# A change to a kernel

A Trainium2 kernel in Tile. Each change is traced through the code before it is run; then its result is given, and at the end why.

## The inputs

From the reference program:

~~~python
D_MODEL = 1024
BATCH = 1
SEQ = 256
DEPTH = 2
N_EVEN = (DEPTH + 1) // 2
N_ODD = DEPTH // 2
NSA_HEADS = 8
NSA_KV_HEADS = 2
NSA_GROUP = NSA_HEADS // NSA_KV_HEADS
NSA_HEAD_DIM = 64
CMP_BLOCK = 32
CMP_STRIDE = 16
SLC_BLOCK = 64
SLC_TOP_N = 16
SLC_LOCAL = 2
WINDOW = 512
Q_BLOCK = 128
FORCED_SCORE = 1e6
GDN_HEADS = 4
GDN_HEAD_DIM = 128
GDN_CONV = 4
GDN_CHUNK = 64
POOL_SIZES = (2, 4, 8, 16)
POOL_GROUP = D_MODEL // 4
D_FF = 2816
N_EXPERTS = 8
TOP_K = 2
D_FF_EXPERT = 3584
ROPE_THETA = 10000.0
LN_EPS = 1e-5
NORM_EPS = 1e-6
DN_ALPHA = (2 * DEPTH) ** 0.25
DN_BETA = (8 * DEPTH) ** -0.25
NSA_Q = NSA_HEADS * NSA_HEAD_DIM
NSA_KV = NSA_KV_HEADS * NSA_HEAD_DIM
NSA_GATES = 3 * NSA_HEADS
GDN_W = GDN_HEADS * GDN_HEAD_DIM
IN_SPLITS = (NSA_Q,) + (NSA_KV,) * 6 + (NSA_GATES,) + (GDN_W,) * 4 + (GDN_HEADS, GDN_HEADS)
D_IN = sum(IN_SPLITS)
D_MIX = NSA_Q + GDN_W
kernel_name = "hybrid_nsa_gdn_pool_moe"
F32 = jnp.float32
~~~

The reference program's inputs, by name, type and shape:

~~~text
x: float32 [1, 256, 1024]
ev_w_in: float32 [1, 1024, 3360]
ev_cmp_pe_k: float32 [1, 32, 64]
ev_cmp_w_k: float32 [1, 32, 64, 64]
ev_cmp_pe_v: float32 [1, 32, 64]
ev_cmp_w_v: float32 [1, 32, 64, 64]
ev_conv_w: float32 [1, 4, 1536]
ev_a_log: float32 [1, 4]
ev_dt_bias: float32 [1, 4]
ev_gdn_norm: float32 [1, 128]
ev_w_out: float32 [1, 1024, 1024]
ev_ln1_g: float32 [1, 1024]
ev_ln1_b: float32 [1, 1024]
ev_ffn_wg: float32 [1, 1024, 2816]
ev_ffn_wu: float32 [1, 1024, 2816]
ev_ffn_wd: float32 [1, 2816, 1024]
ev_ln2_g: float32 [1, 1024]
ev_ln2_b: float32 [1, 1024]
od_pool_w: float32 [1, 4, 256, 256]
od_pool_scale: float32 [1, 1024]
od_ln1_g: float32 [1, 1024]
od_ln1_b: float32 [1, 1024]
od_router_w: float32 [1, 1024, 8]
od_exp_wg: float32 [1, 8, 1024, 3584]
od_exp_wu: float32 [1, 8, 1024, 3584]
od_exp_wd: float32 [1, 8, 3584, 1024]
od_ln2_g: float32 [1, 1024]
od_ln2_b: float32 [1, 1024]
~~~

## The kernel

This version passes the check below. Parts that the changes do not touch are left out, as marked.

~~~python
import math
from contextlib import ExitStack, contextmanager
from types import SimpleNamespace
import numpy as np
import concourse.bass as bass
import concourse.tile as tile
from concourse import mybir
from concourse._compat import with_exitstack
F32 = mybir.dt.float32
F32R = mybir.dt.float32r
I32 = mybir.dt.int32
BF16 = mybir.dt.bfloat16
AF = mybir.ActivationFunctionType
OP = mybir.AluOpType
AX = mybir.AxisListType
PSUM = bass.MemoryType.PSUM
P = 128
S = 256
TT = S // P
D = 1024
KT = D // P
NH, NKV, HD = 8, 2, 64
NCMP, CSTRIDE = 15, 16
GH = 4
CH = 64
DFF = 2816
NE = 8
DFE = 3584
ALPHA = 4.0 ** 0.25
LN_EPS = 1e-5
NORM_EPS = 1e-6
RSQRT_SEED = 0x5F3759DF - (1 << 22) - (1 << 31)
BIG = 1e30
POOL_SIZES = (2, 4, 8, 16)
STG = 2048
HALF = STG // 2
FIRST = 600000
C = 96
ROUNDS = -(-S // C)
def _constants():
# ... lines 41 to 43 left out
    same = (col // CH) == (row // CH)
# ... lines 45 to 51 left out
    def table(pos):
        ang = (pos.astype(np.float32)[:, None] * inv[None, :]).astype(np.float32).astype(np.float64)
        c, s = np.cos(ang), np.sin(ang)
        return np.concatenate([c, c], 1), np.concatenate([-s, s], 1)
# ... lines 56 to 74 left out
    for b in (2, 4, 8, 16, 32):
        m = np.arange(HD) // b
        lv.append(((col // (2 * b)) == m[None, :]) & ((col // b) % 2 == 1))
    parts["lx"] = np.concatenate(lv, 1) * 1.0
    offs, mats, o = {}, [], 0
    for k, v in parts.items():
        offs[k] = (o, v.shape[1])
        o += v.shape[1]
        mats.append(np.broadcast_to(v, (P, v.shape[1])))
    consts = np.ascontiguousarray(np.concatenate(mats, 1).astype(np.float32))
    t = np.arange(S)
# ... lines 86 to 92 left out
CONSTS, OFFS, BANDS = _constants()
@with_exitstack
def hybrid_kernel(ctx, tc, consts, bands, x, ev_w_in, ev_cmp_pe_k, ev_cmp_w_k, ev_cmp_pe_v, ev_cmp_w_v, ev_conv_w,
                  ev_a_log, ev_dt_bias, ev_gdn_norm, ev_w_out, ev_ln1_g, ev_ln1_b, ev_ffn_wg, ev_ffn_wu,
                  ev_ffn_wd, ev_ln2_g, ev_ln2_b, od_pool_w, od_pool_scale, od_ln1_g, od_ln1_b, od_router_w,
                  od_exp_wg, od_exp_wu, od_exp_wd, od_ln2_g, od_ln2_b, out):
    nc = tc.nc
    V, A, T, DMA = nc.vector, nc.scalar, nc.tensor, nc.sync
    persist = ctx.enter_context(tc.tile_pool(name="persist", bufs=1))
    wpool = ctx.enter_context(tc.tile_pool(name="wpool", bufs=4))
    stage_a = ctx.enter_context(tc.tile_pool(name="stage_a", bufs=4))
    ps_tp = ctx.enter_context(tc.tile_pool(name="ps_tp", bufs=2, space=PSUM))
    gone = [0]
    @contextmanager
    def urgent(offset):
        with tc.high_priority(offset - gone[0]):
            first = tc.cur_priority
            yield
            gone[0] += tc.cur_priority - first
    stages = [(stage_a, 4)]
    ring = []
    def stage_tile():
        if not ring:
            for pool, n in stages:
                ring.extend([pool] * n)
        return ring.pop(0).tile([P, STG], F32, name="stg", tag="stg")
    def halves(t, b):
        return r3(t[:, :HALF], b), r3(t[:, HALF:], b)
    def bank(name, pool=None):
        return (pool or ps_mm).tile([P, 512], F32, name=name, tag="bank")
    def r3(ap, b):
        return ap.rearrange("p (a b) -> p a b", b=b)
    def wchunk(loads, b, after=None):
        st = stage_tile()
        width = sum(n for _, n in loads)
        o = 0
        a = None
        for src, n in loads:
            assert src.shape[0] == P
            k = src.shape[1]
            assert n == src.shape[2]
            a = k
            DMA.dma_start(out=r3(st[:, :k * b], b)[:, :, o:o + n], in_=src)
            o += n
        assert o == b
        parts = []
        step = max(1, a // 2) if a * b > HALF else a
        for a0 in range(0, a, step):
            n = step * b
            wh = wpool.tile([P, HALF], F32R, name="wh", tag="wh")
            wl = wpool.tile([P, HALF], F32R, name="wl", tag="wl", bufs=4)
            src = st[:, a0 * b:a0 * b + n]
            with tc.high_priority(100000):
                split(wh[:, :n], wl[:, :n], src, after)
            h3, l3 = r3(wh[:, :n], b), r3(wl[:, :n], b)
            parts += [(h3[:, i], l3[:, i]) for i in range(step)]
        return parts
    def split(hi, lo, src, after=None):
        if after is None:
            A.copy(out=hi, in_=src)
        else:
            A.activation(hi, src, AF.Copy, scale=after)
        V.tensor_tensor(out=lo, in0=src, in1=hi.bitcast(F32), op=OP.subtract)
    def mm3(acc, lh, ll, rh, rl, first, last):
        T.matmul(acc, lhsT=ll, rhs=rh, start=first, stop=False)
        T.matmul(acc, lhsT=lh, rhs=rl, start=False, stop=False)
        T.matmul(acc, lhsT=lh, rhs=rh, start=False, stop=last)
    def krows(w):
        return w.rearrange("(k p) n -> p k n", p=P)
    def bcast_rows(v, n):
        return bass.AP(tensor=v.tensor, offset=v.offset, ap=[[0, P], [1, n]])
    def rsqrt(pool, v, scale, eps, shape, tag):
        t = pool.tile(shape, F32, name=tag + "t", tag=tag + "t")
        y = pool.tile(shape, F32, name=tag + "y", tag=tag + "y")
        z = pool.tile(shape, F32, name=tag + "z", tag=tag + "z")
        V.tensor_scalar(t, v, 0.5 * scale, 0.5 * eps, op0=OP.mult, op1=OP.add)
        V.tensor_scalar(y.bitcast(I32), t.bitcast(I32), -0.5, float(RSQRT_SEED), op0=OP.mult, op1=OP.add)
        for _ in range(3):
            if shape[1] == 1:
                V.scalar_tensor_tensor(z, y, y, t, op0=OP.mult, op1=OP.mult)
            else:
                V.tensor_tensor(out=z, in0=y, in1=y, op=OP.mult)
                V.tensor_tensor(out=z, in0=z, in1=t, op=OP.mult)
            V.scalar_tensor_tensor(y, z, -1.5, y, op0=OP.add, op1=OP.mult)
        return y
    def residual_norm(pool, t, accs, g, b, tmp, alpha=ALPHA, y=None, sums=None, mid=None, then=None):
        r = xt[:, t, :] if y is None else y
        sm_ = pool.tile([P, 2], F32, name="lnsm", tag="lnsm") if sums is None else sums
        if sums is None:
            for nb in range(2):
                xs_ = r[:, nb * 512:(nb + 1) * 512]
                V.scalar_tensor_tensor(xs_, xs_, alpha, accs[nb], op0=OP.mult, op1=OP.add, accum_out=sm_[:, nb:nb + 1])
        V.tensor_scalar(sm_[:, 0:1], sm_[:, 0:1], sm_[:, 1:2], -1.0 / D, op0=OP.add, op1=OP.mult)
        junk = pool.tile([P, D], BF16, name="lnjk", tag="lnjk", bufs=1)
        vs = pool.tile([P, 1], F32, name="lnvs", tag="lnvs")
        A.activation(junk, r, AF.Square, bias=sm_[:, 0:1], accum_out=vs)
        V.scalar_tensor_tensor(tmp, r, sm_[:, 0:1], g, op0=OP.add, op1=OP.mult)
        if mid is not None:
            mid()
        rstd = rsqrt(pool, vs, 1.0 / D, LN_EPS, [P, 1], "lnr")
        if then is not None:
            then(rstd)
        for nb in range(2):
            hs_ = slice(nb * 512, (nb + 1) * 512)
            V.scalar_tensor_tensor(r[:, hs_], tmp[:, hs_], rstd, b[:, hs_], op0=OP.mult, op1=OP.add)
        return rstd
    def load_pair(v1, v2, t=None):
        t = stage_tile() if t is None else t
        DMA.dma_start(out=t[:, :D], in_=bcast_rows(v1, D))
        DMA.dma_start(out=t[:, D:], in_=bcast_rows(v2, D))
        return t[:, :D], t[:, D:]
    def load_vec(pool, v, tag, n=D):
        t = pool.tile([P, n], F32, name=tag, tag=tag)
        DMA.dma_start(out=t, in_=bcast_rows(v, n))
        return t
    NCON, NKEEP = consts.shape[1], OFFS["rc"][0]
    keep = persist.tile([P, NKEEP], F32, name="keep")
    DMA.dma_start(out=keep[:, :P], in_=consts[:, :P])
    xt = persist.tile([P, TT, D], F32, name="xt")
    xv = x[0].rearrange("(t p) d -> p t d", p=P)
    for t in range(TT):
        DMA.dma_start(out=xt[:, t, :], in_=xv[:, t, :])
    def cst(name, rows=P):
        o, n = OFFS[name]
        return keep[:rows, o:o + n] if o < NKEEP else con[:rows, o - NKEEP:o - NKEEP + n]
    ident = cst("ident")
    def transpose_x(src, hi, lo, t, f32=None):
        for g in range(KT // 4):
            tp = bank("xtp", ps_tp)
            for j in range(4):
                k = 4 * g + j
                T.transpose(tp[:, j * P:(j + 1) * P], src[:, k * P:(k + 1) * P], ident)
            v = r3(tp, P)
            sl = (slice(None), slice(4 * g, 4 * g + 4), slice(t * P, (t + 1) * P))
            if f32 is not None:
                A.copy(out=f32[:, 4 * g:4 * g + 4, :], in_=v)
            else:
                split(hi[sl], lo[sl], v)
    front = ExitStack()
    fps = ExitStack()
    ps_mm = fps.enter_context(tc.tile_pool(name="ps_fm", bufs=3, space=PSUM))
    ps_g = fps.enter_context(tc.tile_pool(name="ps_g", bufs=3, space=PSUM))
    fp = front.enter_context(tc.tile_pool(name="front", bufs=1, side="right"))
    fw = front.enter_context(tc.tile_pool(name="fwork", bufs=2, side="right"))
    con = fp.tile([P, NCON - NKEEP], F32, name="con")
    xh = fp.tile([P, KT, S], F32R, name="xh")
    xl = fp.tile([P, KT, S], F32R, name="xl")
    w_in = krows(ev_w_in[0])
    for t in range(TT):
        transpose_x(xt[:, t, :], xh, xl, t)
    gatew = wchunk([(w_in[:, :, 1280:1304], 24), (w_in[:, :, 3352:3360], 8)], 32)
    cwr = fp.tile([48, P], F32, name="cwr")
    DMA.dma_start(out=cwr, in_=ev_conv_w[0].rearrange("j (b p) -> (j b) p", p=P))
    dtb = load_vec(fp, ev_dt_bias[0], "dtb", GH)
    alog = load_vec(fp, ev_a_log[0], "alog", GH)
    kw = [wchunk([(w_in[:, :, 1816:2072], 256)], 256)]
    DMA.dma_start(out=con, in_=consts[:, NKEEP:])
    kw.append(wchunk([(w_in[:, :, 2072:2328], 256)], 256))
    gnorm = load_vec(fp, ev_gdn_norm[0], "gnorm", P)
    DMA.dma_start(out=keep[:, P:], in_=consts[:, P:NKEEP])
    pek = fp.tile([16, 2, P], F32, name="pek")
    DMA.dma_start(out=pek[:, 0], in_=ev_cmp_pe_k[0].rearrange("(a b) d -> a (b d)", b=2))
    DMA.dma_start(out=pek[:, 1], in_=ev_cmp_pe_v[0].rearrange("(a b) d -> a (b d)", b=2))
    tp = bank("cwt", ps_tp)
    T.transpose(tp[:, :48], cwr, cst("ident", 48)[:, :48])
    cw = fp.tile([P, 48], F32, name="cw")
    A.copy(out=cw, in_=tp[:, :48])
    h4 = [P, GH, P]
    sm = [P, TT, GH]
    def col4(ap):
        return ap[:, :, None].to_broadcast(h4)
    def row4(ap):
        return ap[:, None, :].to_broadcast(h4)
    def gt(name, t):
        return fp.tile(h4, F32, name=f"{name}{t}", tag=f"{name}{t}")
    def conv_proj(kind, loaded=None):
        ys = fp.tile([P, GH, S], F32, name="ys%d" % kind)
        for c in range(2):
            c0 = 1304 + kind * 512 + c * 256
            wc = loaded[c] if loaded else wchunk([(w_in[:, :, c0:c0 + 256], 256)], 256)
            for b in range(2):
                h = 2 * c + b
                bi = kind * 4 + h
                acc = bank("accg")[:, :S]
                for k in range(KT):
                    mm3(acc, wc[k][0][:, b * P:(b + 1) * P], wc[k][1][:, b * P:(b + 1) * P], xh[:, k, :], xl[:, k, :],
                        k == 0, k == KT - 1)
                y = ys[:, h, :]
                with tc.high_priority(100):
                    A.activation(y, acc, AF.Copy, scale=cw[:, 36 + bi:37 + bi])
                    for j, s in ((2, 1), (1, 2), (0, 3)):
                        V.scalar_tensor_tensor(y[:, s:], acc[:, :S - s], cw[:, j * 12 + bi:j * 12 + bi + 1], y[:, s:],
                                               op0=OP.mult, op1=OP.add)
        A.activation(ys, ys, AF.Silu)
        return ys
    tok, gd = {(i, t): gt("tok%d" % i, t) for i in (1, 2) for t in range(TT)}, {0: {}, 1: {}}
    E = SimpleNamespace()
    ss = fp.tile([P, 2, TT, GH], F32, name="ss")
    def tokens(kind, ys):
        for t in range(TT):
            tp = r3(bank("gtp", ps_g), P)
            for h in range(GH):
                T.transpose(tp[:, h, :], ys[:, h, t * P:(t + 1) * P], ident)
            if kind == 2:
                V.tensor_tensor(out=tok[2, t], in0=tp, in1=col4(E.betar[:, t, :]), op=OP.mult)
                continue
            for h in range(GH):
                jk = fw.tile([P, P], BF16, name="jk", tag="jk", bufs=1)
                A.activation(jk, tp[:, h, :], AF.Square, accum_out=ss[:, kind, t, h:h + 1])
            if kind == 1:
                A.copy(out=tok[1, t], in_=tp)
    acc = bank("accs")[:32, :S]
    for k in range(KT):
        mm3(acc, *gatew[k], xh[:, k, :], xl[:, k, :], k == 0, k == KT - 1)
    smT = fp.tile([32, S], F32, name="smT")
    A.copy(out=smT, in_=acc)
    tp = bank("smt", ps_tp)
    for t in range(TT):
        T.transpose(tp[:, t * 32:(t + 1) * 32], smT[:, t * P:(t + 1) * P], cst("ident", 32)[:, :32])
    small = fp.tile([P, TT, 32], F32, name="small")
    A.copy(out=small, in_=r3(tp[:, :64], 32))
    sg = fp.tile([P, TT, 28], F32, name="sg")
    beta = sg[:, :, 24:28]
    gg = fp.tile(sm, F32, name="gg")
    with tc.high_priority(300):
# ... lines 318 to 320 left out
        nea = fp.tile([P, GH], F32, name="nea")
        A.activation(nea, alog, AF.Exp)
        ad = fp.tile(sm, F32, name="ad")
        V.tensor_tensor(out=ad, in0=small[:, :, 28:32], in1=dtb[:, None, :].to_broadcast(sm), op=OP.add)
        u1 = fp.tile(sm, F32, name="u1")
        V.scalar_tensor_tensor(u1, ad, -1.0, ad, op0=OP.mult, op1=OP.max)
        A.activation(u1, u1, AF.Exp, scale=-1.0)
        w1 = fp.tile(sm, F32, name="w1")
        V.tensor_scalar(w1, u1, 1.0, None, op0=OP.add)
        lnw = fp.tile(sm, F32, name="lnw")
        A.activation(lnw, w1, AF.Ln)
        V.tensor_scalar(w1, w1, -1.0, None, op0=OP.add)
        z0 = fp.tile(sm, F32, name="z0")
# ... lines 334 to 345 left out
        gcl = fp.tile([P, TT, 8], F32, name="gcl")
# ... lines 347 to 349 left out
    for t in range(TT):
        gr = r3(bank("gr", ps_g), P)
        for h in range(GH):
            T.matmul(gr[:, h, :], lhsT=gg[:, t, h:h + 1].to_broadcast([P, P]), rhs=cst("ucum"), start=True,
                     stop=True)
# ... lines 355 to 360 left out
        A.activation(d2, d2, AF.Exp)
        egr.append(e)
        dec.append(d1)
        dect.append(d2)
    ekd = fp.tile(sm, F32, name="ekd")
    V.tensor_tensor(out=ekd, in0=gcl[:, :, 4:8], in1=gc, op=OP.subtract)
    A.activation(ekd, ekd, AF.Exp)
    beg = fp.tile(sm, F32, name="beg")
    A.activation(beg, gc, AF.Exp)
    ysk = conv_proj(1, kw)
    with tc.high_priority(600):
        tokens(1, ysk)
        betar2 = fp.tile(sm, F32, name="betar2")
# ... lines 374 to 376 left out
        for t in range(TT):
            g = gd[t]
            kk = r3(bank("kk", ps_g), P)
            lm = dec[t]
            for h in range(GH):
                kh = ysk[:, h, t * P:(t + 1) * P]
                T.matmul(kk[:, h, :], lhsT=kh, rhs=kh, start=True, stop=True)
                V.scalar_tensor_tensor(lm[:, h, :], kk[:, h, :], betar2[:, t, h:h + 1], lm[:, h, :],
                                       op0=OP.mult, op1=OP.mult)
            tp = r3(bank("ltp", ps_g), P)
            for h in range(GH):
                T.transpose(tp[:, h, :], lm[:, h, :], ident)
            lt = gt("lt", t)
# ... lines 390 to 394 left out
        def transposed(t):
            tp = r3(bank("ttp", ps_tp), P)
            for h in range(GH):
                T.transpose(tp[:, h, :], gd[t]["Tm"][:, h, :], ident)
            A.copy(out=gd[t]["Tt"], in_=tp)
        for t in range(TT):
            transposed(t)
        for lvl in range(5):
            b = 2 << lvl
            for t in range(TT):
                g = gd[t]
                left = g["Tm"].rearrange("p h (n s b) -> p h n s b", s=2, b=b)[:, :, :, 0, :]
                xp = r3(bank("xp", ps_g)[:, :GH * HD], HD)
                for h in range(GH):
                    T.matmul(xp[:, h, :], lhsT=g["lt"][:, h, :], rhs=left[:, h], start=True, stop=True)
                xs = fw.tile([P, GH, HD], F32, name="xs", tag="xs")
                V.tensor_tensor(out=xs, in0=xp,
                                in1=cst("lx")[:, None, lvl * HD:(lvl + 1) * HD].to_broadcast([P, GH, HD]), op=OP.mult)
                yp = r3(bank("yp", ps_g)[:, :GH * HD], HD)
                for h in range(GH):
                    T.matmul(yp[:, h, :], lhsT=g["Tt"][:, h, :], rhs=xs[:, h, :], start=True, stop=True)
                V.tensor_tensor(out=left, in0=left, in1=yp.rearrange("p h (n b) -> p h n b", b=b), op=OP.subtract)
                transposed(t)
    def rope(src, nh, ctab, stab, rows, dst):
        t1 = fw.tile([P, 8, HD], F32, name="rp1", tag="rp1", bufs=1)
        t2 = fw.tile([P, 8, HD], F32, name="rp2", tag="rp2", bufs=1)
        t1, t2 = t1[:rows, :nh], t2[:rows, :nh]
        hf = HD // 2
        cb = ctab[:, None, :].to_broadcast([rows, nh, HD])
        sb = stab[:, None, :].to_broadcast([rows, nh, HD])
        V.tensor_tensor(out=t1, in0=src, in1=cb, op=OP.mult)
        V.tensor_tensor(out=t2[:, :, :hf], in0=src[:, :, hf:], in1=sb[:, :, :hf], op=OP.mult)
        V.tensor_tensor(out=t2[:, :, hf:], in0=src[:, :, :hf], in1=sb[:, :, hf:], op=OP.mult)
        for d in dst:
            V.tensor_tensor(out=d, in0=t1, in1=t2, op=OP.add)
    def tok_proj(c0, width, name="accn"):
        accs = [bank(name) for _ in range(TT)]
        if width == 512:
            parts = [(w_in[:, 4 * c:4 * c + 4, c0:c0 + 512], 4 * c) for c in range(2)]
        else:
            parts = [(w_in[:, :, c0:c0 + width], 0)]
        for src, k0 in parts:
            wc = wchunk([(src, width)], width)
            for t in range(TT):
                for k in range(len(wc)):
                    kk_ = k0 + k
                    mm3(accs[t][:, :width], xh[:, kk_, t * P:(t + 1) * P], xl[:, kk_, t * P:(t + 1) * P],
                        *wc[k], kk_ == 0, kk_ == KT - 1)
        return accs
    rc, rs = r3(cst("rc"), HD), r3(cst("rs"), HD)
    qT = fp.tile([P, 4, S], F32, name="nqT")
    KTt = fp.tile([P, NKV, 2, S], F32, name="nkT")
    Vt = fp.tile([P, TT, 2, NKV, HD], F32, name="nV")
    kraw = fp.tile([P, TT, 2, P], F32, name="kraw")
    def keys(br):
        for t in range(TT):
            kd2 = fw.tile([P, NKV, 2, HD], F32, name="kd2", tag="kd2")
            rope(r3(kraw[:, t, br], HD), NKV, rc[:, t, :], rs[:, t, :], P, [kd2[:, :, 0, :], kd2[:, :, 1, :]])
            tp = bank("ktp")
            for kv in range(NKV):
                T.transpose(tp[:, kv * P:(kv + 1) * P], kd2[:, kv].rearrange("p a b -> p (a b)"), ident)
            A.copy(out=KTt[:, :, br, t * P:(t + 1) * P], in_=r3(tp[:, :256], P))
    def delta_q():
        E.ysq = conv_proj(0)
        with tc.high_priority(900):
            tokens(0, E.ysq)
            rn = rsqrt(fp, ss, 1.0, NORM_EPS, [P, 2, TT, GH], "l2")
            E.betar = fp.tile(sm, F32, name="betar")
            V.tensor_tensor(out=E.betar, in0=rn[:, 1], in1=beta, op=OP.mult)
            E.rnq = fp.tile(sm, F32, name="rnq")
            V.tensor_scalar(E.rnq, rn[:, 0], float(P) ** -0.5, None, op0=OP.mult)
            V.tensor_tensor(out=beg, in0=beg, in1=betar2, op=OP.mult)
    def delta_v():
        E.ysv = conv_proj(2)
    def delta_rule():
        with tc.high_priority(0):
            tokens(2, E.ysv)
            for t in range(TT):
# ... lines 473 to 477 left out
                wb = r3(bank("wb", ps_g), P)
                for h in range(GH):
                    T.matmul(wb[:, h, :], lhsT=kbg[:, h, :], rhs=g["Tt"][:, h, :], start=True, stop=True)
                wT = gt("lt", t)
                A.copy(out=wT, in_=wb)
                ub = r3(bank("ub", ps_g), P)
                for h in range(GH):
                    T.matmul(ub[:, h, :], lhsT=g["Tt"][:, h, :], rhs=vb[:, h, :], start=True, stop=True)
                u = gt("dec", t)
# ... lines 487 to 489 left out
                ib = r3(bank("ib", ps_g), P)
                for h in range(GH):
                    T.matmul(ib[:, h, :], lhsT=ysk[:, h, ts_], rhs=E.ysq[:, h, ts_], start=True, stop=True)
                itr = dect[t]
# ... lines 494 to 499 left out
            for t in range(TT):
# ... lines 501 to 503 left out
                for c in range(P // CH):
                    r = slice(c * CH, (c + 1) * CH)
                    if state is None:
                        V.tensor_copy(vn[r], g["u"][r])
                    else:
                        sp = r3(bank("sp", ps_g), P)
                        for h in range(GH):
                            T.matmul(sp[r, h, :], lhsT=g["wT"][:, h, r], rhs=state[:, h, :], start=True, stop=True)
                        V.tensor_tensor(out=vn[r], in0=g["u"][r], in1=sp[r], op=OP.subtract)
                    if t < TT - 1 or c < P // CH - 1:
                        kv = r3(bank("kv", ps_g), P)
                        for h in range(GH):
                            T.matmul(kv[:, h, :], lhsT=g["kd"][r, h, :], rhs=vn[r, h, :], start=True, stop=True)
                        nst = fw.tile(h4, F32, name="state", tag="state")
                        if state is None:
                            A.copy(out=nst, in_=kv)
                        else:
                            last = c * CH + CH - 1
                            for h in range(GH):
                                V.scalar_tensor_tensor(nst[:, h, :], state[:, h, :], egr[t][:, h, last:last + 1],
                                                       kv[:, h, :], op0=OP.mult, op1=OP.add)
                    for h in range(GH):
                        if state is not None:
                            T.matmul(ob[r, h, :], lhsT=g["qg"][:, h, r], rhs=state[:, h, :], start=True, stop=False)
# ... lines 528 to 531 left out
                A.copy(out=o, in_=ob)
                E.og.append(o)
    def z_gate():
        E.zt = fp.tile([P, TT, 512], F32, name="zt")
        accs = tok_proj(2840, 512, "accz")
        for t in range(TT):
            A.activation(E.zt[:, t, :], accs[t], AF.Silu)
            zz = r3(E.zt[:, t, :], P)
            V.tensor_tensor(out=zz, in0=zz, in1=row4(gnorm), op=OP.mult)
    def sparse_qkv():
        accs = tok_proj(512, 512)
        E.cds = {}
        for t in range(TT):
            for i in range(2):
                E.cds[t, i] = fw.tile([P, NKV, 2, HD], F32, name="cd", tag="cd", bufs=4)
                A.copy(out=E.cds[t, i], in_=r3(accs[t][:, i * P:(i + 1) * P], HD)[:, :, None, :].to_broadcast([P, NKV, 2, HD]))
            A.copy(out=kraw[:, t, 0], in_=accs[t][:, 256:384])
            A.copy(out=Vt[:, t, 0].rearrange("p a b -> p (a b)"), in_=accs[t][:, 384:512])
        accs = tok_proj(1024, 256)
        for t in range(TT):
            A.copy(out=kraw[:, t, 1], in_=accs[t][:, :P])
            A.copy(out=Vt[:, t, 1].rearrange("p a b -> p (a b)"), in_=accs[t][:, P:256])
        accs = tok_proj(0, 512)
        for t in range(TT):
            qr = fw.tile([P, NH, HD], F32, name="qr", tag="qr")
            rope(r3(accs[t], HD), NH, rc[:, t, :], rs[:, t, :], P, [qr])
            tp = r3(bank("qtp"), P)
            for j in range(4):
                T.transpose(tp[:, j, :], qr[:, 2 * j:2 * j + 2, :].rearrange("p a b -> p (a b)"), ident)
            A.copy(out=qT[:, :, t * P:(t + 1) * P], in_=tp)
    def sparse_keys():
        keys(0)
        keys(1)
        E.KC = fp.tile([P, 32], F32, name="KC")
        E.VC = fp.tile([P, 4, HD], F32, name="VC")
        for i, wsrc in enumerate((ev_cmp_w_k, ev_cmp_w_v)):
# ... lines 568 to 576 left out
            pe = fw.tile([P, 16], F32, name="pe", tag="pe")
            A.copy(out=pe, in_=pt[:, :16])
            tb = fw.tile([P, 16, NKV, 16], F32, name="tb", tag="qr")
# ... lines 580 to 592 left out
            if i == 0:
                kcd = fw.tile([32, 2, HD], F32, name="kcd", tag="kcd", bufs=1)
# ... lines 595 to 598 left out
            else:
                v32 = fw.tile([32, HD], F32, name="v32", tag="v32", bufs=1)
# ... lines 601 to 606 left out
    def delta_out():
        with tc.high_priority(30):
            so = fp.tile(sm, F32, name="so")
            for t in range(TT):
                for h in range(GH):
                    jk = fw.tile([P, P], BF16, name="jk", tag="jk", bufs=1)
# ... lines 613 to 615 left out
            for t in range(TT):
                zz = r3(E.zt[:, t, :], P)
                tp = r3(bank("otp", ps_g), P)
                for h in range(GH):
                    V.scalar_tensor_tensor(E.og[t][:, h, :], E.og[t][:, h, :], rn[:, t, h:h + 1], zz[:, h, :],
                                           op0=OP.mult, op1=OP.mult)
                    T.transpose(tp[:, h, :], E.og[t][:, h, :], ident)
                split(oth[:, 4:8, t * P:(t + 1) * P], otl[:, 4:8, t * P:(t + 1) * P], tp)
    E.gates = sg[:, :, 0:24].rearrange("p t (h c) -> p t h c", c=3)
    oth, otl = xh, xl
    def compressed():
        E.PCT = fp.tile([P, 2, S], F32, name="PCT")
        cneg, cval = r3(cst("cneg"), 16), r3(cst("cval"), 16)
        c8 = [P, NH, 16]
        for t in range(TT):
# ... lines 631 to 636 left out
            s1 = fw.tile(c8, F32, name="cs1", tag="cs1")
            m1 = fw.tile([P, NH], F32, name="cm1", tag="cm1")
# ... lines 639 to 645 left out
            d1 = fw.tile([P, NH], F32, name="cd1", tag="cd1")
# ... lines 647 to 650 left out
            pc = fw.tile([P, NH, 32], F32, name="pc", tag="pc")
# ... lines 652 to 662 left out
    def attend(pair):
# ... lines 664 to 666 left out
        for t in range(TT):
# ... lines 668 to 671 left out
            for hh, sb in enumerate(sbs):
                dg = sb[:, :, t * P:nk]
                V.tensor_tensor(out=dg, in0=dg, in1=causal[:, None, :].to_broadcast([P, 2, P]), op=OP.add)
                mx = fw.tile([P, 2], F32, name="nmx", tag="nmx", bufs=4)
                V.tensor_reduce(out=mx, in_=sb, axis=AX.X, op=OP.max)
                V.tensor_scalar(mx, mx, -(HD ** -0.5), None, op0=OP.mult)
                pr = fw.tile([P, 2, S], F32, name="npr", tag="npr", bufs=4)
                sm_ = fw.tile([P, 2], F32, name="nsm", tag="nsm", bufs=4)
# ... lines 680 to 688 left out
        for hh in range(2):
            for br in range(2):
                tp = bank("npt", ps_tp)
                for t in range(TT):
                    for kb in range(t + 1):
                        o = t * P if kb == 0 else S
                        T.transpose(tp[:, o:o + P], prs[hh, t][:, br, kb * P:(kb + 1) * P], ident)
                pts[hh, br] = fw.tile([P, 3 * P], F32, name="npT", tag="npT", bufs=4)
# ... lines 697 to 703 left out
            for hh, hp in enumerate(rows):
                T.matmul(ob[hp, P:S], lhsT=Vt[:, 1, br, kv, :], rhs=pts[hh, br][:, S:], start=False, stop=br == 1)
        split(oth[:, pair, :], otl[:, pair, :], ob)
    def ahead(section, offset):
        with tc.high_priority(offset):
            section()
    delta_q()
    ahead(sparse_qkv, 400)
    ahead(delta_v, 400)
    ahead(sparse_keys, 900)
    delta_rule()
    ahead(z_gate, 600)
    delta_out()
    ahead(compressed, 300)
    for pair in range(NH // 2):
        attend(pair)
    w_out = krows(ev_w_out[0])
    def out_half(c, nb, pool):
        wc = wchunk([(w_out[:, 4 * c:4 * c + 4, nb * 512:(nb + 1) * 512], 512)], 512)
        accs = []
        for t in range(TT):
            acc = bank("acco", pool)
            for k in range(4):
                kk_ = 4 * c + k
                mm3(acc, oth[:, kk_, t * P:(t + 1) * P], otl[:, kk_, t * P:(t + 1) * P], *wc[k], k == 0, k == 3)
            accs.append(acc)
        return accs
    for nb in range(2):
        for t, acc in enumerate(out_half(1, nb, (ps_g, ps_mm)[nb])):
            xs_ = xt[:, t, nb * 512:(nb + 1) * 512]
            V.scalar_tensor_tensor(xs_, xs_, ALPHA, acc, op0=OP.mult, op1=OP.add)
    g1, b1 = load_pair(ev_ln1_g[0], ev_ln1_b[0])
    wo = [wchunk([(w_out[:, 0:4, nb * 512:(nb + 1) * 512], 512)], 512) for nb in range(2)]
    accs = []
    for t in range(TT):
        for nb in range(2):
            acc = bank("acco", (ps_mm, ps_g)[t])
            for k in range(4):
                mm3(acc, oth[:, k, t * P:(t + 1) * P], otl[:, k, t * P:(t + 1) * P], *wo[nb][k], k == 0, k == 3)
            accs.append(acc)
    front.close()
    lnp = ctx.enter_context(tc.tile_pool(name="lnp", bufs=2))
    late = ctx.enter_context(tc.tile_pool(name="late", bufs=1))
    stage_b = ctx.enter_context(tc.tile_pool(name="stage_b", bufs=7))
    stages.append((stage_b, 7))
    NF = DFF // P
    ffn = ExitStack()
    mp = ctx.enter_context(tc.tile_pool(name="mp", bufs=1, side="right"))
    hid = [ffn.enter_context(tc.tile_pool(name="hid%d" % i, bufs=1, side="right")) for i in range(5)]
    def m_tile(i, name, dt=F32):
        return mp.tile([P, STG], dt, name=name, tag="m%d" % i)
    def h_tile(i, name, dt=F32):
        return hid[i].tile([P, STG], dt, name=name, tag="h")
    xh, xl = (r3(m_tile(i, "x1", F32R), S) for i in range(2))
    tmp = r3(h_tile(1, "tmp"), D)
    with tc.high_priority(FIRST):
        for t in range(TT):
            residual_norm(lnp, t, accs[2 * t:2 * t + 2], g1, b1, tmp[:, t], 1.0)
            transpose_x(xt[:, t, :], xh, xl, t)
    fps.close()
    ps_mm = ctx.enter_context(tc.tile_pool(name="ps_mm", bufs=6, space=PSUM))
    hh_, hl_ = [], []
    fg, fu, fd = krows(ev_ffn_wg[0]), krows(ev_ffn_wu[0]), krows(ev_ffn_wd[0])
    def swiglu_block(gacc, uacc, width, hi, lo, n=P):
        hs = late.tile([P, 512], F32, name="hs", tag="hs", bufs=2)
        hs = hs[:n, :width]
        A.activation(hs, gacc[:n, :width], AF.Silu)
        V.tensor_tensor(out=hs, in0=hs, in1=uacc[:n, :width], op=OP.mult)
        tp = bank("htp", ps_tp)
        for j in range(width // P):
            T.transpose(tp[:, j * n:(j + 1) * n], hs[:, j * P:(j + 1) * P], cst("ident", n)[:, :n])
        split(hi, lo, r3(tp[:, :width // P * n], n))
    for f0 in range(0, DFF, 512):
        width = min(512, DFF - f0)
        ac = {}
        for nm, wsrc in (("g", fg), ("u", fu)):
            for t in range(TT):
                ac[nm, t] = bank("acc" + nm)
            if width == 512:
                parts = [(wsrc[:, 4 * c:4 * c + 4, f0:f0 + 512], 4 * c) for c in range(2)]
            else:
                parts = [(wsrc[:, :, f0:f0 + width], 0)]
            if f0 == 0 and nm == "g":
                parts = [(sum((wchunk([(src, width)], width) for src, _ in parts), []), 0)]
            for src, k0 in parts:
                wc = src if f0 == 0 and nm == "g" else wchunk([(src, width)], width)
                for t in range(TT):
                    for k in range(len(wc)):
                        kk_ = k0 + k
                        mm3(ac[nm, t][:, :width], xh[:, kk_, t * P:(t + 1) * P], xl[:, kk_, t * P:(t + 1) * P],
                            *wc[k], kk_ == 0, kk_ == KT - 1)
        hbh, hbl = halves(m_tile(2, "hhl", F32R) if f0 == 2048 else h_tile((1, 2, 3, 4, 0, 0)[f0 // 512], "hhl", F32R), S)
        for t in range(TT):
            sl = (slice(None), slice(0, width // P), slice(t * P, (t + 1) * P))
# ... lines 798 to 800 left out
    def pool_weights():
        st = stage_tile()
        DMA.dma_start(out=r3(st, 256), in_=od_pool_w[0].rearrange("g (c p) d -> p (g c) d", p=P))
        sc = stage_tile()[:, :D]
        DMA.dma_start(out=sc, in_=bcast_rows(od_pool_scale[0], D))
        v = st.rearrange("p (g c d) -> p g c d", c=2, d=256)
        s4 = sc.rearrange("p (g d) -> p g d", d=256)[:, :, None, :].to_broadcast([P, 4, 2, 256])
        V.tensor_tensor(out=v, in0=v, in1=s4, op=OP.mult)
        split(xh, xl, r3(st, 256))
        return [(xh[:, i], xl[:, i]) for i in range(8)]
    accs = {(t, nb): bank("accd") for t in range(TT) for nb in range(2)}
    def down(t, f, w):
        for nb in range(2):
            hs_ = slice(nb * 512, (nb + 1) * 512)
            mm3(accs[t, nb], hh_[f][:, t * P:(t + 1) * P], hl_[f][:, t * P:(t + 1) * P], w[0][:, hs_], w[1][:, hs_],
                done[t] == 0, done[t] == NF - 1)
        done[t] += 1
    done = [0, 0]
    order = list(range(16, NF)) + list(range(16))
    for f in order[:-4:2]:
        wc = wchunk([(fd[:, f:f + 2, :], D)], D)
        for t in range(TT):
            for i in range(2):
                down(t, f + i, wc[i])
    wc = sum((wchunk([(fd[:, f:f + 2, :], D)], D) for f in order[-4::2]), [])
    for t in range(TT):
        for f, w in zip(order[-4:], wc):
# ... lines 828 to 833 left out
    def pool_mean(t):
        yh, yl = (r3(wpool.tile([P, HALF], F32R, name="y", tag=n), P) for n in ("wh", "wl"))
# ... lines 836 to 847 left out
    def pool_mix(yh, yl):
        accs = []
        for nb in range(2):
            acc = bank("accp")
            for g in range(2):
                for c in range(2):
                    k = 4 * nb + 2 * g + c
                    mm3(acc[:, g * 256:(g + 1) * 256], yh[:, k], yl[:, k],
                        *pwc[k], c == 0, c == 1)
            accs.append(acc)
        return accs
    rw = late.tile([P, KT, NE], F32, name="rw")
    DMA.dma_start(out=rw, in_=krows(od_router_w[0]))
    b8 = late.tile([P, TT * C], F32, name="b8", tag="oh")[:KT, :P]
    DMA.dma_start(out=b8, in_=od_ln1_b[0].rearrange("(k p) -> k p", p=P))
    tp = bank("b8t", ps_tp)
    T.transpose(tp[:, :KT], b8, cst("ident", KT)[:, :KT])
    bcol = late.tile([P, KT], F32, name="bcol")
    A.copy(out=bcol, in_=tp[:, :KT])
    tp = bank("brw", ps_tp)
    for k in range(KT):
        T.matmul(tp[:, :NE], lhsT=bcol[:, k:k + 1].to_broadcast([P, P]), rhs=rw[:, k, :], start=k == 0, stop=k == KT - 1)
    brw = late.tile([P, NE], F32, name="brw")
    A.copy(out=brw, in_=tp[:, :NE])
    cbf = late.tile([P, 2, P], BF16, name="cbf")
# ... lines 873 to 875 left out
    pcol = late.tile([P, 1], F32, name="pcol")
    number = late.tile([P, TT], BF16, name="number")
    junk = lnp.tile([P, D], BF16, name="lnjk", tag="lnjk", bufs=1)[:, :P]
# ... lines 879 to 881 left out
    means, mixed = [], []
    tmp = r3(h_tile(1, "tmp"), D)
    for t in range(TT):
        with urgent(FIRST):
            residual_norm(lnp, t, [accs[t, nb] for nb in range(2)], g2, b2, tmp[:, t])
            means.append(pool_mean(t))
    for t in range(TT):
        with urgent(FIRST):
            mixed.append(pool_mix(*means[t]))
    e3 = [P, TT, NE]
    lgs = late.tile(e3, F32, name="lgs")
    route = late.tile([P, 3, TT, NE], F32, name="route")
    rank, sel, gate = route[:, 0], route[:, 1], route[:, 2]
    selb = late.tile(e3, BF16, name="selb")
    tri = r3(cst("tri"), NE)
    for t in range(TT):
        with urgent(FIRST):
            lg = bank("lg")
            x2T = r3(wpool.tile([P, HALF], F32, name="x2T", tag="wh"), P)
            tmp = wpool.tile([P, D], F32, name="tmp3", tag="wl")
            def logits():
                transpose_x(tmp, None, None, t, f32=x2T)
                for k in range(KT):
                    T.matmul(lg[:, :NE], lhsT=x2T[:, k, :], rhs=rw[:, k, :], start=k == 0, stop=k == KT - 1)
            def choose(rstd):
                V.scalar_tensor_tensor(lgs[:, t, :], lg[:, :NE], rstd, brw, op0=OP.mult, op1=OP.add)
                li = lgs[:, t, None, :].to_broadcast([P, NE, NE])
                lj = lgs[:, t, :, None].to_broadcast([P, NE, NE])
                eq = late.tile([P, NE, NE], F32, name="eq", tag="eq", bufs=2)
                V.tensor_tensor(out=eq, in0=li, in1=lj, op=OP.is_equal)
                V.tensor_tensor(out=eq, in0=eq, in1=tri, op=OP.mult)
                gr_ = late.tile([P, NE, NE], F32, name="gr_", tag="gr_", bufs=2)
# ... lines 914 to 917 left out
                V.tensor_scalar(sel[:, t], sel[:, t], 1.5, None, op0=OP.is_lt)
            residual_norm(lnp, t, mixed[t], g3, b3, tmp, mid=logits, then=choose)
    with urgent(FIRST):
        rk = bank("rk")
# ... lines 922 to 927 left out
        after = late.tile([P, 1], F32, name="after")
        V.tensor_scalar(after, sel[:, 1, 0:1], 0.0, 1.0, op0=OP.mult, op1=OP.add)
    ffn.close()
    stage_c = [ctx.enter_context(tc.tile_pool(name="stage_c%d" % i, bufs=1, side="right")) for i in range(5)]
    stages += [(stage_c[i], 1) for i in (3, 4, 0, 1, 2)]
    rowbuf = r3(m_tile(0, "rowbuf"), D)
    ehl = m_tile(1, "ehl", F32R)
    eh, el = (r3(ehl[:, o:o + KT * C], C) for o in (0, KT * C))
    hbc = m_tile(2, "hbc", F32R)
    hbd = late.tile([P, 2, 4 * C], F32R, name="hbd")
    pairs = [(r3(h, C), r3(l, C)) for h, l in ((hbc[:, 0:4 * C], hbc[:, 4 * C:8 * C]), (hbc[:, 8 * C:12 * C], hbc[:, 12 * C:16 * C]),
                                               (hbc[:, 16 * C:20 * C], ehl[:, 2 * KT * C:2 * KT * C + 4 * C]), (hbd[:, 0], hbd[:, 1]))]
    turn = [0]
    def hpair():
        turn[0] = (turn[0] + 1) % 4
        return pairs[turn[0]]
    def bc(ap):
        return ap[:, :, None].to_broadcast(e3)
# ... lines 946 to 949 left out
    def slots(e, dt=F32):
        oh = late.tile([P, TT * C], F32, name="oh", tag="oh")
        oh = r3(oh if dt is F32 else oh[:, :C].bitcast(dt), C)
        for t in range(TT):
            V.tensor_scalar(oh[:, t, :], iota[:, :C], rank[:, t, e:e + 1], sel[:, t, e:e + 1], op0=OP.is_equal, op1=OP.mult)
        return oh
    def places(oh):
        tp = bank("ohT", ps_tp)
        for t in range(TT):
            T.transpose(tp[:C, t * P:(t + 1) * P], oh[:, t, :], ident)
        ot = late.tile([P, S], F32R, name="ot", tag="ot")[:C]
        A.copy(out=ot, in_=tp[:C, :S])
        return ot
    def gather(e):
        oh = slots(e)
        for half in range(2):
            gb = r3(bank("gb", ps_tp)[:, :4 * C], C)
            for j in range(4):
                k = 4 * half + j
                for t in range(TT):
                    T.matmul(gb[:, j, :], lhsT=xt[:, t, k * P:(k + 1) * P], rhs=oh[:, t, :],
                             start=t == 0, stop=t == TT - 1)
            split(eh[:, 4 * half:4 * half + 4, :], el[:, 4 * half:4 * half + 4, :], gb)
        return oh
    def fetch(e):
        ohb = slots(e, BF16)
        ix = bank("ix", ps_tp)[:C, 0:1]
        for t in range(TT):
            T.matmul(ix, lhsT=ohb[:, t, :], rhs=number[:, t:t + 1], start=t == 0, stop=t == TT - 1)
        idx = late.tile([P, 1], I32, name="idx", tag="idx")[:C]
        V.tensor_copy(idx, ix)
        nc.gpsimd.indirect_dma_start(out=rowbuf[:C, 0], out_offset=None, in_=xd,
                                     in_offset=bass.IndirectOffsetOnAxis(ap=idx, axis=0))
    def turned():
        for half in range(2):
            gb = bank("gb", ps_tp)
            for j in range(4):
                k = 4 * half + j
                T.transpose(gb[:, j * C:(j + 1) * C], rowbuf[:C, 0, k * P:(k + 1) * P], cst("ident", C)[:, :C])
            split(eh[:, 4 * half:4 * half + 4, :], el[:, 4 * half:4 * half + 4, :], r3(gb[:, :4 * C], C))
    BLOCKS = [(f0, min(1024, DFE - f0)) for f0 in range(0, DFE, 1024)]
    def expert(wg, wu, wd, ahead=None, after=None, during=None):
        dacc = []
        def up_block(b):
# ... lines 994 to 996 left out
            for nm, wsrc in (("g", wg), ("u", wu)):
                ac[nm] = [bank("acc" + nm)[:C] for _ in range(width // 512)]
                first = (after,) if after is not None and nm == "g" and b == 0 else ()
                for c in range(KT // nk):
                    wc = wchunk([(wsrc[:, nk * c:nk * c + nk, f0:f0 + width], width)], width, *first)
                    for k in range(nk):
                        kk_ = nk * c + k
                        for i, acc in enumerate(ac[nm]):
                            hs_ = slice(i * 512, (i + 1) * 512)
                            mm3(acc, eh[:, kk_, :], el[:, kk_, :], wc[k][0][:, hs_], wc[k][1][:, hs_],
                                kk_ == 0, kk_ == KT - 1)
            made = []
            for ga, ua in zip(ac["g"], ac["u"]):
                made.append(hpair())
                swiglu_block(ga, ua, 512, *made[-1], C)
            return made
        def down_block(b, made):
# ... lines 1014 to 1016 left out
            f0, width = BLOCKS[b][0] // P, BLOCKS[b][1] // P
            loads = [wd[:, f0 + f:f0 + f + 2, :] for f in range(0, width, 2)]
            wcs = [wchunk([(src, D)], D) for src in loads] if last else None
            for nbs in ([0], [1]) if last else ([0, 1],):
                for c, src in enumerate(loads):
                    wc = wcs[c] if last else wchunk([(src, D)], D)
                    for k in range(2):
                        hb, hc = made[(2 * c + k) // 4]
                        f = (2 * c + k) % 4
                        for nb in nbs:
                            hs_ = slice(nb * 512, (nb + 1) * 512)
                            mm3(dacc[nb], hb[:, f, :], hc[:, f, :], wc[k][0][:, hs_], wc[k][1][:, hs_],
                                b == 0 and c == 0 and k == 0, last and c == len(loads) - 1 and k == 1)
        prev = up_block(0)
        if during is not None:
# ... lines 1032 to 1042 left out
    def store(e, dacc):
        for nb in range(2):
            A.copy(out=rowbuf[:C, 1, nb * 512:(nb + 1) * 512], in_=dacc[nb])
        nc.gpsimd.dma_start(out=yd[1 + e * C:1 + (e + 1) * C, :], in_=rowbuf[:C, 1])
    def scatter(dacc, ot, gcol):
        for nb in range(2):
            yh_, yl_ = (hbc[:C, (2 * nb + i) * 512:(2 * nb + i + 1) * 512] for i in range(2))
            split(yh_, yl_, dacc[nb])
            for t in range(TT):
                sb = bank("scat", ps_tp)
                T.matmul(sb, lhsT=ot[:, t * P:(t + 1) * P], rhs=yl_, start=True, stop=False)
                T.matmul(sb, lhsT=ot[:, t * P:(t + 1) * P], rhs=yh_, start=False, stop=True)
                xs_ = yt[:, t, nb * 512:(nb + 1) * 512]
                V.scalar_tensor_tensor(xs_, sb, gcol[:, t:t + 1], xs_, op0=OP.mult, op1=OP.add,
                                       accum_out=sums[:, t, nb:nb + 1])
    eg, eu, ed = od_exp_wg[0], od_exp_wu[0], od_exp_wd[0]
    sums = late.tile([P, TT, 2], F32, name="sums")
# ... lines 1060 to 1063 left out
    nmax = late.tile([P, 1], I32, name="nmax")
    V.tensor_reduce(out=nmax, in_=rk[:, 16:24], axis=AX.X, op=OP.max)
    pick = late.tile([P, 2, TT, NE], F32, name="pick")
    twoi = late.tile([P, 2, TT], I32, name="twoi")
    gates = late.tile([P, 2, TT], F32, name="gates")
    def picks(made):
        m0 = late.tile([P, TT], F32, name="m0")
        late1 = late.tile([P, 2], F32, name="late1")
        V.tensor_scalar(late1[:, 0:1], el[:, KT - 1, 0:1].bitcast(F32), 0.0, 1.0, op0=OP.mult, op1=OP.add)
        V.tensor_scalar(late1[:, 1:2], late1[:, 0:1], float(C), None, op0=OP.mult)
        V.tensor_scalar(gate, lgs, late1[:, 0:1], None, op0=OP.mult)
# ... lines 1075 to 1084 left out
        two = late.tile([P, 2, TT], F32, name="two")
# ... lines 1086 to 1099 left out
    def collect():
        kept["yt"] = r3(m_tile(0, "yt"), D)
        stages.remove((stage_c[2], 1))
        ring[:] = [pool for pool in ring if pool is not stage_c[2]]
        kept["rows"] = r3(stage_c[2].tile([P, STG], F32, name="rows", tag="stg"), D)
        for i, rows in enumerate((kept["yt"], kept["rows"])):
            for t in range(TT):
                nc.gpsimd.indirect_dma_start(out=rows[:, t, :], out_offset=None, in_=yd,
                                             in_offset=bass.IndirectOffsetOnAxis(ap=twoi[:, i, t:t + 1], axis=0))
    def add_up(made):
        one = late.tile([P, 1], F32, name="one")
        V.tensor_scalar(one, made[0][0][:, 0, 0:1].bitcast(F32), 1.0, 1.0, op0=OP.max, op1=OP.min)
        V.tensor_scalar(gates, gates, one, None, op0=OP.mult)
        yb, rows = kept["yt"], kept["rows"]
        for t in range(TT):
            V.tensor_scalar(yb[:, t, :], yb[:, t, :], gates[:, 0, t:t + 1], None, op0=OP.mult)
            V.scalar_tensor_tensor(yb[:, t, :], rows[:, t, :], gates[:, 1, t:t + 1], yb[:, t, :], op0=OP.mult, op1=OP.add)
        for t in range(TT):
            V.scalar_tensor_tensor(yb[:, t, :], xt[:, t, :], ALPHA, yb[:, t, :], op0=OP.mult, op1=OP.add)
    for e in range(NE):
        end = e == NE - 1
        if end:
            collect()
        dacc = expert(krows(eg[e]), krows(eu[e]), krows(ed[e]), None if end else e + 1, after if e == 0 else None,
                      {0: picks, NE - 1: add_up}.get(e))
        if not end:
# ... lines 1126 to 1130 left out
    g4, b4 = load_pair(od_ln2_g[0], od_ln2_b[0], stage_c[0].tile([P, STG], F32, name="g4b4", tag="stg"))
    tmp4 = r3(stage_c[1].tile([P, STG], F32, name="tmp4", tag="stg"), D)
    most = nc.values_load(nmax[0:1, 0:1], min_val=0, max_val=S)
    with tc.If(most > C):
        ring.clear()
        stages[:] = [(stage_a, 4)]
        with tc.For_i(0, ROUNDS - 1, 1):
            V.tensor_scalar(rank, rank, -float(C), None, op0=OP.add)
            with tc.For_i(0, NE, 1) as i:
                def sub(w):
                    return w[bass.ds(i, 1)].rearrange("o (k p) n -> p (o k) n", p=P)
                ot = places(gather(0))
                scatter(expert(sub(eg), sub(eu), sub(ed)), ot, gate[:, :, 0])
                sh = late.tile([P, 3, TT, NE], F32, name="sh", tag="sh")
# ... lines 1145 to 1148 left out
    for t in range(TT):
        residual_norm(lnp, t, None, g4, b4, tmp4[:, t], y=yt[:, t, :], sums=sums[:, t, :])
        for nb in range(2):
            hs_ = slice(nb * 512, (nb + 1) * 512)
            DMA.dma_start(out=ov[:, t, hs_], in_=yt[:, t, hs_])
_INS = ['x', 'ev_w_in', 'ev_cmp_pe_k', 'ev_cmp_w_k', 'ev_cmp_pe_v', 'ev_cmp_w_v', 'ev_conv_w', 'ev_a_log',
# ... lines 1155 to 1157 left out
_OUTS = [((1, 256, 1024), 'float32')]
def kernel(**inputs):
# ... lines 1160 to 1166 left out
    for name, a in (("consts", CONSTS), ("bands", BANDS)):
        arrays[f"in_{name}_dram"] = a
        args.append(nc.dram_tensor(f"in_{name}_dram", a.shape, _mybir.dt.from_np(a.dtype), kind="ExternalInput").ap())
    for name in _INS:
        a = _np.ascontiguousarray(inputs[name])
        arrays[f"in_{name}_dram"] = a
        args.append(nc.dram_tensor(f"in_{name}_dram", a.shape, _mybir.dt.from_np(a.dtype), kind="ExternalInput").ap())
    for i, (shape, dtype) in enumerate(_OUTS):
        dt = _mybir.dt.from_np(_np.dtype(dtype))
        args.append(nc.dram_tensor(f"out_{i}_dram", shape, dt, kind="ExternalOutput").ap())
# ... lines 1177 to 1182 left out
~~~

## The check

Each version is built for the chip and then run in the instruction-level simulator with its race detector on. The run must end, and the outputs must be finite and agree with the reference within bounds. A version can fail by a data race, a semaphore race, a deadlock, NaN or inf, wrong values, a read of memory that it has not written, or a refusal by the build. The simulator fills memory that was never written with NaN and refuses most reads of bytes that still belong to an earlier tile. Tile gives a tile its slot at its first write; tiles of one tag take their slots in the order in which the code first writes them, while other ready work may be reordered; a deadlock over slots is found when the kernel is built.

## Change 1, to the kernel above

~~~diff
--- before.py
+++ after.py
@@ -122,7 +122,7 @@
         return (pool or ps_mm).tile([P, 512], F32, name=name, tag="bank")
     def r3(ap, b):
         return ap.rearrange("p (a b) -> p a b", b=b)
-    def wchunk(loads, b, after=None):
+    def wchunk(loads, b, after=None, homes=None):
         st = stage_tile()
         width = sum(n for _, n in loads)
         o = 0
@@ -139,8 +139,11 @@
         step = max(1, a // 2) if a * b > HALF else a
         for a0 in range(0, a, step):
             n = step * b
-            wh = wpool.tile([P, HALF], F32R, name="wh", tag="wh")
-            wl = wpool.tile([P, HALF], F32R, name="wl", tag="wl", bufs=4)
+            if homes:
+                wh, wl = homes.pop(0)
+            else:
+                wh = wpool.tile([P, HALF], F32R, name="wh", tag="wh")
+                wl = wpool.tile([P, HALF], F32R, name="wl", tag="wl", bufs=4)
             src = st[:, a0 * b:a0 * b + n]
             with tc.high_priority(100000):
                 split(wh[:, :n], wl[:, :n], src, after)
@@ -266,7 +269,7 @@
     def gt(name, t):
         return fp.tile(h4, F32, name=f"{name}{t}", tag=f"{name}{t}")
     def conv_proj(kind, loaded=None):
-        ys = fp.tile([P, GH, S], F32, name="ys%d" % kind)
+        ys = fp.tile([P, GH, S], F32, name="ys%d" % kind, tag="ys%d" % kind)
         for c in range(2):
             c0 = 1304 + kind * 512 + c * 256
             wc = loaded[c] if loaded else wchunk([(w_in[:, :, c0:c0 + 256], 256)], 256)
@@ -733,14 +736,15 @@
             xs_ = xt[:, t, nb * 512:(nb + 1) * 512]
             V.scalar_tensor_tensor(xs_, xs_, ALPHA, acc, op0=OP.mult, op1=OP.add)
     g1, b1 = load_pair(ev_ln1_g[0], ev_ln1_b[0])
-    wo = [wchunk([(w_out[:, 0:4, nb * 512:(nb + 1) * 512], 512)], 512) for nb in range(2)]
-    accs = []
+    homes = [tuple(fp.tile([P, GH, S], F32R, name="wo%d" % i, tag="ys%d" % i).rearrange("p a b -> p (a b)") for i in (1, 2))]
+    wo = [wchunk([(w_out[:, 0:4, nb * 512:(nb + 1) * 512], 512)], 512, homes=homes) for nb in range(2)]
+    accs = {}
     for t in range(TT):
-        for nb in range(2):
+        for nb in ((0, 1), (1, 0))[t]:
             acc = bank("acco", (ps_mm, ps_g)[t])
             for k in range(4):
                 mm3(acc, oth[:, k, t * P:(t + 1) * P], otl[:, k, t * P:(t + 1) * P], *wo[nb][k], k == 0, k == 3)
-            accs.append(acc)
+            accs[t, nb] = acc
     front.close()
     lnp = ctx.enter_context(tc.tile_pool(name="lnp", bufs=2))
     late = ctx.enter_context(tc.tile_pool(name="late", bufs=1))
@@ -758,7 +762,7 @@
     tmp = r3(h_tile(1, "tmp"), D)
     with tc.high_priority(FIRST):
         for t in range(TT):
-            residual_norm(lnp, t, accs[2 * t:2 * t + 2], g1, b1, tmp[:, t], 1.0)
+            residual_norm(lnp, t, [accs[t, nb] for nb in range(2)], g1, b1, tmp[:, t], 1.0)
             transpose_x(xt[:, t, :], xh, xl, t)
     fps.close()
     ps_mm = ctx.enter_context(tc.tile_pool(name="ps_mm", bufs=6, space=PSUM))
~~~

### Trace

**Step 1. Hunks in order.**
- `wchunk` gains `homes=None`.
- Inside its part loop, `if homes: wh, wl = homes.pop(0)` replaces the two `wpool` tiles when the list is non-empty.
- `conv_proj` gives `ys` the explicit tag `ys%d` in pool `fp` (bufs=1).
- `homes` is built with one pair, `wo1` and `wo2`, in `fp` under tags `ys1` and `ys2`. Both `wo` chunks receive it, `accs` becomes a dict, and for t=1 the `nb` order is (1, 0).
- `residual_norm` receives `[accs[t, nb] for nb in range(2)]`.

**Step 2. How many parts take a home?**
Each `wo` chunk has source shape [128, 4, 512], so a=4 and b=512. a*b = 2048 > 1024, so step = 2 and a0 = 0, 2, with n = 1024.
- nb=0, a0=0: `homes` holds one pair, which is popped. `wh` = wo1 and `wl` = wo2.
- nb=0, a0=2: the list is empty and falsy, so slots come from `wpool`.
- nb=1, a0=0 and a0=2: `wpool` again.

Could the pop meet an empty list? No, `if homes:` guards it. Could one pair be handed out twice? No, `pop(0)` removes it. That leaves three `wpool` pairs against bufs=4, where there were four.

**Step 3. Shape and dtype of the home.**
`fp.tile([P, GH, S], F32R)` is 4*256 = 1024 elements per partition, 4096 bytes. `.rearrange("p a b -> p (a b)")` gives [128, 1024], so `wh[:, :1024]` is the whole of it. `r3(wh[:, :n], 512)` gives [128, 2, 512] and the parts are `h3[:, 0]` and `h3[:, 1]`, each [128, 512].
In `split`, ScalarE writes `hi` as F32R, and VectorE reads `hi.bitcast(F32)` and `src` and writes `lo` as F32R. All are SBUF operands starting at partition 0 and 4-byte aligned, so the two SBUF inputs of the subtract share a start quadrant. The Trainium skill's page on the Vector engine warns only about inputs that start in different quadrants. The matmuls get the same F32R operand type as from `wpool`.

**Step 4. Does the explicit tag change allocation of `ys`?**
`conv_proj(1)`, `conv_proj(0)` and `conv_proj(2)` give tags ys1, ys0 and ys2, three separate 4096-byte slots. `ysk` has to coexist with `E.ysq`, since the `ib` matmul reads both, so the earlier version must already have given them different slots under their names. Growth is therefore nil. Apart from the homes `wo1` and `wo2`, no other printed tile in `fp` carries tags ys0 to ys2.

**Step 5. Is the old content of ys1 and ys2 finished with?**
Printed readers of `ysk`: `tokens(1, ysk)`, the `kk` matmuls, and in `delta_rule` `lhsT=ysk[:, h, ts_]`. Reader of `E.ysv`: `tokens(2, E.ysv)` at the start of `delta_rule`'s body. All come earlier in the code than the `homes` line. The following sections `z_gate`, `delta_out`, `compressed`, `attend` and `out_half` show no read of either in their printed lines. The omitted parts of `compressed`, `attend`, `delta_out` and `delta_rule` are not visible and are not guessed at; they too precede the `homes` line in the code.
The new tiles are first written by `split`, after those readers in program order. The slot is granted only after the old tile's release, which depends on all of its accessors, so the PE reads are ordered before the ScalarE and VectorE writes. The suspicion of a write over live data closes on that release.

**Step 6. Can raising the split by 100000 make a slot cycle?**
The split of part 0 has `tc.high_priority(100000)`, but it needs the ys1 slot (hi) and the ys2 slot (lo). Those are freed by `ib` and the `tokens(2)` transposes. Do these need something that the waiting part holds? Part 0 holds one stage tile. Stage tiles share tag `stg` and are first written in code order; everything feeding `ysq`, `ysv` and `ysk` used earlier stage tiles. The `g1`/`b1` tile holds a second stage slot until `residual_norm`, and wo[0] and wo[1] use two more: three of four, none wanted by the delta sections.
In `wpool`, wo parts 1 to 3 follow the `out_half` parts in tag order, and the `ib` inputs use only earlier ones. Part 1 may be split before part 0; they are under different tags, so nothing blocks. No cycle forms.

**Step 7. What happens with the freed `wpool` slot?**
The FFN's first gate weights form two chunks of two parts, four pairs held until the FFN matmuls. One may now be taken before the `wo` matmuls finish. The other three wait for wo parts 1 to 3, already first written ahead of them in tag order. The `wo` matmuls need nothing from the FFN, so they run, release, and the chain continues.

**Step 8. Banks and matmul order.**
Earlier: `out_half(1, 0, ps_g)` takes two banks and `out_half(1, 1, ps_mm)` two; both are consumed by the `xs_` updates. Now:
- t=0: nb 0, 1 in `ps_mm`.
- t=1: nb 1, 0 in `ps_g`.

Each pool has 3 bufs. The third request reuses a released bank once the earlier `xs_` update has read it; that update waits for nothing after it. Each accumulator is its own 2 KiB bank, with start at k=0 and stop at k=3, so no group shares a zero region. Swapping nb for t=1 changes no group's k order.

Dictionary keys: (0,0), (0,1), (1,1), (1,0). `residual_norm` asks for `accs[t, 0]` and `accs[t, 1]` in that order, and its `accs[nb]` is added to columns nb*512. Had the old list index remained, t=1 would have swapped halves; the keyed form prevents it. `accs` is rebound later by `{(t, nb): bank("accd") ...}` before its next use.

**Step 9. Closing `front` with the homes alive.**
`wo[0][0]` and `wo[0][1]` live in `fp`, read by k=0, 1 of the nb=0 groups for both t. All those matmuls are issued before `front.close()`. `oth` and `otl` are also in `fp` and are read by the same matmuls, so no later deadline is added.
New pools over that space (`mp`, `hid`, `late`, `stage_b`, perhaps `lnp`) must wait for the last matmul. Could `tmp` for t=0 be needed by t=1's matmuls? Those need ps_g banks, `oth`, and the weights; none waits for `residual_norm(0)`. No loop.

**Step 10. Other users of the changed function.**
Every other `wchunk` call omits `homes`. In `expert`, `*first` supplies at most `after` as the third positional argument, so it cannot land in `homes`, which is fourth.

**Step 11. Weighing.**
No step leads to a failure. The riskiest access is the write of wo1 and wo2 over `ysk` and `E.ysv` under raised priority; it closes on the shared tags `ys%d` with all visible readers earlier in the code. Unseen lines leave a little doubt. The forecast is that the version builds, ends, and agrees with the reference.

Verdict before the run: it passes the check (chance of passing: 92 in 100).

### Result

The version passed the check.

## Why change 1 passed

A near version deadlocked:

~~~text
DeadlockException: Deadlock detected!
Tile woxh_2152 (needed by I-2160, InstTensorCopy from kernel.py::155) is waiting for a slot of tag 'xh' of pool 'front' (bufs=1); all of that tag's slots are held by xh_85.
Tile stg_2435 (needed by I-2436, InstDMACopy from kernel.py::135) is waiting for a slot of tag 'stg' (without tag= or offset=, a tile's tag is its name) of pool 'stage_a' (bufs=4); all of that tag's slots are held by stg_2149, stg_2158, stg_2341, stg_2401.
[cut]
~~~

From that version to this one:

~~~diff
--- before.py
+++ after.py
@@ -239,6 +239,6 @@
     fw = front.enter_context(tc.tile_pool(name="fwork", bufs=2, side="right"))
     con = fp.tile([P, NCON - NKEEP], F32, name="con")
-    xh = fp.tile([P, KT, S], F32R, name="xh", tag="xh")
-    xl = fp.tile([P, KT, S], F32R, name="xl", tag="xl")
+    xh = fp.tile([P, KT, S], F32R, name="xh")
+    xl = fp.tile([P, KT, S], F32R, name="xl")
     w_in = krows(ev_w_in[0])
     for t in range(TT):
@@ -737,16 +737,13 @@
             V.scalar_tensor_tensor(xs_, xs_, ALPHA, acc, op0=OP.mult, op1=OP.add)
     g1, b1 = load_pair(ev_ln1_g[0], ev_ln1_b[0])
-    woh, wol = (fp.tile([P, KT, S], F32R, name="wo" + n, tag=n).rearrange("p a b -> p (a b)") for n in ("xh", "xl"))
-    ysr = [fp.tile([P, GH, S], F32R, name="woy%d" % i, tag="ys%d" % i).rearrange("p a b -> p (a b)") for i in range(3)]
-    homes = [(woh[:, :HALF], wol[:, :HALF]), (woh[:, HALF:], wol[:, HALF:]), (ysr[0], ysr[1]),
-             (ysr[2], wpool.tile([P, HALF], F32R, name="wl", tag="wl", bufs=4))]
+    homes = [tuple(fp.tile([P, GH, S], F32R, name="wo%d" % i, tag="ys%d" % i).rearrange("p a b -> p (a b)") for i in (1, 2))]
     wo = [wchunk([(w_out[:, 0:4, nb * 512:(nb + 1) * 512], 512)], 512, homes=homes) for nb in range(2)]
-    accs = []
+    accs = {}
     for t in range(TT):
-        for nb in range(2):
+        for nb in ((0, 1), (1, 0))[t]:
             acc = bank("acco", (ps_mm, ps_g)[t])
             for k in range(4):
                 mm3(acc, oth[:, k, t * P:(t + 1) * P], otl[:, k, t * P:(t + 1) * P], *wo[nb][k], k == 0, k == 3)
-            accs.append(acc)
+            accs[t, nb] = acc
     front.close()
     lnp = ctx.enter_context(tc.tile_pool(name="lnp", bufs=2))
@@ -766,5 +763,5 @@
     with tc.high_priority(FIRST):
         for t in range(TT):
-            residual_norm(lnp, t, accs[2 * t:2 * t + 2], g1, b1, tmp[:, t], 1.0)
+            residual_norm(lnp, t, [accs[t, nb] for nb in range(2)], g1, b1, tmp[:, t], 1.0)
             transpose_x(xt[:, t, :], xh, xl, t)
     fps.close()
~~~

The easiest break was a home that sits on an operand of the very matmuls that consume it. The near version did this: `woh, wol` took tags `xh` and `xl`, while the code sets `oth, otl = xh, xl`. The first write of `woxh_2152` (an `InstTensorCopy`, the `A.copy` in `split`) needs the slot held by `xh_85`. That tile is released only after its last reader, `mm3(acc, oth[:, k, ...], otl[:, k, ...], *wo[nb][k], ...)`, and that matmul needs the split weights. The message names the slot and its holder; the full loop follows from the code. The `stg_2435` wait is likely a consequence, since undone splits and `g1, b1` hold stage tiles.

Here the home pair uses `tag="ys%d" % i` for 1 and 2. The printed readers of `ysk` and `E.ysv` are `tokens`, the `kk` matmuls and the `ib` matmuls. None of them needs a `wo` weight, and all stand before `homes`, so the release comes first. `xh` and `xl` are allocated once in `fp`. The remaining three part pairs go to `wpool` with bufs=4.

The rule comes from Tile's slot handling and the message: a slot is free only after every accessor of its holder, so a new tile that has to take that slot must not feed one of those accessors.

The trace in hindsight. The forecast was right. Steps 5 and 6 decided it: the old `ys1` and `ys2` tiles have only earlier readers, and none of those readers depends on a wo part. Step 9 noticed that `oth` and `otl` lie in `fp` and are read by the same matmuls, but did not draw the contrast with tags `xh` and `xl`. Recounted: one home pair, three `wpool` pairs, 4096 bytes per home, three stage slots for `g1, b1` and the two `wo` chunks. Step 8 is one off in its bank count: with 3 bufs, `out_half` takes two banks of each pool, so the third request can take the remaining buffer and it is the fourth that needs a bank released by an `xs_` update; the conclusion stands. Step 5 left the omitted bodies of `compressed`, `attend`, `delta_out` and `delta_rule` open; step 4 inferred separate `ys` slots from coexistence. The pass settles for the build that no slot cycle exists and for the simulator that the values agree. No run on a chip is shown.

To carry over. When a weight tile is given the slot of an older tile through a shared tag, list every accessor of the old tile, reader or writer, aliases such as `oth, otl = xh, xl` included, and check that none of them needs the new tile.
